# A change to a kernel

A Trainium2 kernel in Tile. Each change is traced through the code before it is run; then its result is given, and at the end why.

## The inputs

From the reference program:

~~~python
D_MODEL = 1024
BATCH = 1
SEQ = 512
DEPTH = 1
CHUNK = 64
Q_BLOCK = 128
D_A = D_MODEL // 2
N_A = 64
H_A = D_A // N_A
LORA_W = max(32, int(round(1.8 * D_A ** 0.5 / 32)) * 32)
LORA_A = max(32, int(round(1.8 * D_A ** 0.5 / 32)) * 32)
LORA_G = max(32, int(round(0.6 * D_A ** 0.8 / 32)) * 32)
LNX_EPS = 64e-5
D_B = D_MODEL // 2
HD_B = 64
H_B = D_B // HD_B
D_FF = ((8 * D_MODEL // 3 + 255) // 256) * 256
RMS_EPS = 1e-6
SHIFT_COLS = 3 * D_A + LORA_W + LORA_A + LORA_G
FOX_COLS = 3 * D_B + H_B
IN_COLS = SHIFT_COLS + FOX_COLS + 2 * D_MODEL
kernel_name = "rwkv7_fox_gated_macaron_block"
_drawn_inputs = setup_inputs
def setup_inputs(seed: int = 0) -> dict:
    key = jax.random.key(seed)
    ks = jax.random.split(key, 28)
    L = DEPTH
    f32 = jnp.float32
    def nrm(k, shape, scale):
        return jax.random.normal(k, shape, f32) * scale
    def gain(k, shape):
        return 1.0 + 0.05 * jax.random.normal(k, shape, f32)
    return {
        "x": nrm(ks[0], (BATCH, SEQ, D_MODEL), 1.0),
        "ffn1_norm": gain(ks[1], (L, D_MODEL)),
        "ffn1_w1": nrm(ks[2], (L, D_MODEL, D_FF), D_MODEL ** -0.5),
        "ffn1_w3": nrm(ks[3], (L, D_MODEL, D_FF), D_MODEL ** -0.5),
        "ffn1_w2": nrm(ks[4], (L, D_FF, D_MODEL), D_FF ** -0.5),
        "mix_norm": gain(ks[5], (L, D_MODEL)),
        "w_in": nrm(ks[6], (L, D_MODEL, IN_COLS), D_MODEL ** -0.5),
        "shift_mu": jax.random.uniform(ks[7], (L, SHIFT_COLS), f32),
        "rwkv_w0": jax.random.uniform(ks[8], (L, D_A), f32, -6.5, -1.5),
        "rwkv_w_up": nrm(ks[9], (L, LORA_W, D_A), 0.5 * LORA_W ** -0.5),
        "rwkv_a0": nrm(ks[10], (L, D_A), 0.1),
        "rwkv_a_up": nrm(ks[11], (L, LORA_A, D_A), LORA_A ** -0.5),
        "rwkv_g_up": nrm(ks[12], (L, LORA_G, D_A), LORA_G ** -0.5),
        "rwkv_k_k": 0.85 + 0.05 * jax.random.normal(ks[13], (L, D_A), f32),
        "rwkv_k_a": gain(ks[14], (L, D_A)),
        "rwkv_r_k": nrm(ks[15], (L, H_A, N_A), 0.1),
        "rwkv_lnx_g": gain(ks[16], (L, D_A)),
        "rwkv_lnx_b": nrm(ks[17], (L, D_A), 0.02),
        "rwkv_proj": nrm(ks[18], (L, D_A, D_MODEL), D_A ** -0.5),
        "fox_f_bias": 2.0 + 0.5 * jax.random.normal(ks[19], (L, H_B), f32),
        "fox_q_norm": gain(ks[20], (L, HD_B)),
        "fox_k_norm": gain(ks[21], (L, HD_B)),
        "fox_proj": nrm(ks[22], (L, D_B, D_MODEL), D_B ** -0.5),
        "w_out": nrm(ks[23], (L, D_MODEL, D_MODEL), D_MODEL ** -0.5),
        "ffn2_norm": gain(ks[24], (L, D_MODEL)),
        "ffn2_w1": nrm(ks[25], (L, D_MODEL, D_FF), D_MODEL ** -0.5),
        "ffn2_w3": nrm(ks[26], (L, D_MODEL, D_FF), D_MODEL ** -0.5),
        "ffn2_w2": nrm(ks[27], (L, D_FF, D_MODEL), D_FF ** -0.5),
        "final_norm": gain(jax.random.fold_in(key, 99), (D_MODEL,)),
    }
def setup_inputs(seed=0):
    import zlib
    import numpy as np
    out = dict(_drawn_inputs(seed))
    spreads = {}
    factors = {'rwkv_w_up': 8.0,
     'rwkv_a0': 5.371,
     'rwkv_k_k': 4.188,
     'rwkv_k_a': 3.855,
     'rwkv_lnx_g': 4.191,
     'rwkv_lnx_b': 8.0,
     'fox_q_norm': 7.86,
     'fox_k_norm': 8.0,
     'ffn2_norm': 3.047}
    for name, (base, spread) in spreads.items():
        noise = np.random.default_rng([zlib.crc32(name.encode()), seed]).standard_normal(out[name].shape)
        drawn = base * np.exp(spread * noise) if base else spread * noise
        out[name] = __import__('jax').numpy.asarray(drawn.astype(out[name].dtype))
    for name, factor in factors.items():
        out[name] = (out[name] * factor).astype(out[name].dtype)
    return out
~~~

## The kernel

This version passes the check below. Parts that the changes do not touch are left out, as marked.

~~~python
import math
from contextlib import ExitStack
import concourse.bass as bass
import concourse.tile as tile
from concourse import mybir
from concourse.masks import make_identity
from concourse._compat import with_exitstack
F32 = mybir.dt.float32
F32R = mybir.dt.float32r
BF16 = mybir.dt.bfloat16
AF = mybir.ActivationFunctionType
ALU = mybir.AluOpType
AX = mybir.AxisListType
PSUM = bass.MemoryType.PSUM
DRAM = bass.MemoryType.DRAM
P = 128
T = 512
D = 1024
KD = D // P
# ... lines 20 to 22 left out
NP = DA // P
C = 32
NC = T // C
# ... lines 26 to 32 left out
PAR_Q, PAR_K, PAR_F = 66, 67, 68
PAR_N = 69
PAD = 32
COL_W = 3 * DA
COL_G = COL_W + 64
COL_Q = COL_W + 160
COL_KF = COL_Q + 512
# ... lines 40 to 50 left out
):
    nc = tc.nc
    dve, act, pool, pe = nc.vector, nc.scalar, nc.gpsimd, nc.tensor
    cp = ctx.enter_context(tc.tile_pool(name="cp", bufs=1))
    xp = ctx.enter_context(tc.tile_pool(name="xp", bufs=1))
    wp = ctx.enter_context(tc.tile_pool(name="wp", bufs=2))
    tp = ctx.enter_context(tc.tile_pool(name="tp", bufs=4))
    pm = ctx.enter_context(tc.tile_pool(name="pm", bufs=2, space=PSUM))
    pr = ctx.enter_context(tc.tile_pool(name="pr", bufs=3, space=PSUM))
    pf = ctx.enter_context(tc.tile_pool(name="pf", bufs=3, space=PSUM))
    dp = ctx.enter_context(tc.tile_pool(name="dp", bufs=1, space=DRAM))
    def bank(name, pool_=None):
        pool_ = pool_ or pm
        return pool_.tile([P, T], F32, tag="b", name=name)
    def tmp(name, shape=(P, T), dt=F32, tag="t", **kw):
        return tp.tile(list(shape), dt, tag=tag, name=name, **kw)
    ident = cp.tile([P, P], F32, name="ident")
# ... lines 68 to 83 left out
    epsr = cp.tile([P, 1], F32, name="epsr")
# ... lines 85 to 90 left out
    sel = cp.tile([P, 8], F32, name="sel")
    def load_raw(aps, kt, n, raw=None, keep=False):
        if raw is None:
            raw = wp.tile([P, kt, n], F32, tag="raw", name="raw", bufs=4)
        for c0, src in aps:
            got = nc.sync.dma_start(raw[:, :, c0:c0 + src.shape[1]],
                                    src.rearrange("(k p) c -> p k c", p=P))
            if keep:
                tc.keep_in_program_order(got)
        return raw
    def split_w(raw, kt, n, eng=None, own=None):
        if own is None:
            hi = wp.tile([P, kt, n], F32R, tag="whi", name="whi", bufs=2)
            lo = wp.tile([P, kt, n], F32R, tag="wlo", name="wlo", bufs=2)
        elif isinstance(own, int):
            hi, lo = [xp.tile([P, kt, n], F32R, tag=f"x{i}{own}", name=f"own{i}{own}") for i in "hl"]
        else:
            hi, lo = own
        act.copy(hi[:], raw[:])
        (eng or dve).tensor_tensor(lo[:], raw[:], hi[:].bitcast(F32), op=ALU.subtract)
        return hi, lo
    def load_w(aps, kt, n, eng=None, own=None, keep=False):
        return split_w(load_raw(aps, kt, n, keep=keep), kt, n, eng, own)
    def mm3(ps, whi, wlo, xhi, xlo, first, last, keep=False):
# ... lines 115 to 130 left out
        for i, part in enumerate(parts):
# ... lines 132 to 146 left out
    class Norm:
        def __init__(s, gain):
            s.hi, s.lo, s.gain, s.n = [None] * KD, [None] * KD, gain, 0
            s.acc = None
            s.rstd = None
        def scale(s, c, eng=None):
# ... lines 153 to 162 left out
        def square(s, c, eng=None):
            if s.n == 0:
                s.acc = xp.tile([P, T], F32, tag="acc", name="acc", bufs=2)
                act.activation(s.acc[:], xT[c][:], AF.Square)
            else:
                sq = tmp("sq")
                act.activation(sq[:], xT[c][:], AF.Square)
                if s.n < KD - 1:
                    s.tail = (eng or pool).tensor_tensor(s.acc[:], s.acc[:], sq[:], op=ALU.add)
                else:
                    s.last = sq
            s.n += 1
# ... lines 175 to 183 left out
        def root(s):
            ln = tmp("rln")
            ln_act(ln[:], s.ps[:], bias=epsr[:, 0:1], scale=1.0 / D)
            s.rstd = xp.tile([P, T], F32, tag="rstd", name="rstd")
# ... lines 188 to 192 left out
        def cols(s, ps, whi, wlo, m, holes=(), ks=range(KD)):
# ... lines 194 to 200 left out
    def pc(i):
        return par[:, i:i + 1]
# ... lines 203 to 205 left out
    for _ in range(8):
# ... lines 207 to 211 left out
    with tc.tile_pool(name="x0", bufs=1) as x0:
        keep = tc.keep_in_program_order
# ... lines 214 to 229 left out
        def copy(c):
            keep(act.copy(xT[c][:], xtps[c][:]))
        def part(c, lo, eng=dve):
# ... lines 233 to 252 left out
        for _ in range(4):
# ... lines 254 to 314 left out
        for k in range(4, KD):
            for n in range(3):
                done = product(1, k, n)
        first.append([i.ins for i in (hi3, lo3, done)])
# ... lines 319 to 328 left out
    def f32(ap):
        return ap.bitcast(F32)
# ... lines 331 to 376 left out
    class Seven:
        def __init__(s, nrm, w1, w3, hp, store, place, own, area, both, half, mid, out):
            s.nrm, s.w, s.hp, s.store, s.place = nrm, (w1, w3), hp, store, place
            s.area, s.mid, s.out = area, mid, out
            s.S = area[:, 0:4 * T].rearrange("p (b n) -> p b n", n=T)
            s.bh, s.bl = [both[:, i * 2 * T:(i + 1) * 2 * T] for i in range(2)]
            s.dh, s.dl = [half[:, i * T:(i + 1) * T] for i in range(2)]
            s.tags = [f"e{j}" for j in range(2 * own)] + [f"h{i}{j}" for j in range(KF - 8 + own, KF) for i in "hl"]
            s.E = [[], [], [], []]
            s.ready = {}
            s.carry = [[], [], []]
# ... lines 388 to 427 left out
        def run(s, j, kind, nxt):
# ... lines 429 to 432 left out
            new = {}
# ... lines 434 to 478 left out
            rstd = s.nrm.rstd
# ... lines 480 to 485 left out
            if kind == "S":
# ... lines 487 to 508 left out
                ws = [s.flat(ah, 0, 4), s.bh[:, 0:T], s.bh[:, T:2 * T], s.flat(ah, 4, 8), s.flat(ch, 0, 4), s.dh, s.flat(ch, 4, 8)]
# ... lines 510 to 565 left out
        def last(s):
# ... lines 567 to 569 left out
    keep = tc.keep_in_program_order
    def ffn(nrm, w1, w3, w2, nxt, during=(), first=None, final=None, seven=None):
        with tc.tile_pool(name="hp", bufs=1) as hp:
            hh, hl, done = [], [], []
# ... lines 574 to 576 left out
            def place_h(j):
                got = []
                for i in "hl":
                    n = 2 * (j - 10) + (i == "l")
                    pool_, tag = (rtp, f"{seven['stream']}{n}") if 0 <= n < KD else (hp, f"h{i}{j}")
                    got.append(pool_.tile([P, T], F32R, name=f"h{i}{j}", tag=tag))
# ... lines 583 to 590 left out
            def evacuate():
                while done:
# ... lines 593 to 605 left out
                    rest = dve.tensor_tensor(lo[:], h[:], f32(hi[:]), op=ALU.subtract)
                    store(hi, lo)
                    if sv:
                        sv.end = [gate_, rest]
            sv = Seven(nrm, w1, w3, hp, store, place_h, seven["own"], *seven["places"](hp)) if seven else None
            for j in range(KF):
                c0 = j * P
                if sv and seven["from"] <= j < seven["to"]:
                    kinds = ["S" if i in seven["fast"] else "P" for i in (j, j + 1)]
                    if j == seven["from"]:
                        sv.ready[j] = {"p": [load_w([(0, w[0][:, c0:c0 + P])], KD, P) for w in (w1, w3)]}
                    sv.run(j, *kinds)
                    if j == seven["to"] - 1:
                        sv.last()
# ... lines 620 to 625 left out
                else:
                    pa = bank("pa", pf if early else pm)
                    pb = bank("pb", pr)
                    gates = []
                    got = sv.ready.pop(j)["p"] if sv and j in sv.ready else (None, None)
                    for ps, w, ready in ((pa, w1, got[0]), (pb, w3, got[1])):
                        with ExitStack() as order:
                            for i in behind if early else ():
                                order.enter_context(tc.issue_after(i))
                            mms = nrm.cols(ps[:], *(ready or load_w([(0, w[0][:, c0:c0 + P])], KD, P)), P, gates)
                        if early and w is w1:
                            with tc.issue_after(mms[-1].ins):
# ... lines 638 to 646 left out
                if j in during:
                    with tc.issue_after(pin.ins):
                        during[j]()
                done.append((j, pa, pb))
                if nrm.rstd is not None:
                    evacuate()
                for n in range(2):
                    if sv and j == seven["sums"][n]:
                        with ExitStack() as order:
                            for i in sv.end if first else ():
                                order.enter_context(tc.issue_after(i.ins))
# ... lines 658 to 663 left out
            for m in range(KD - (final is not None)):
                ps = bank("pd")
                for k0, kn in cuts:
                    wh, wl = load_w([(0, w2[0][k0 * P:(k0 + kn) * P, m * P:(m + 1) * P])], kn, P)
# ... lines 668 to 670 left out
                if sv:
                    o = tmp("fo")
                    dve.tensor_tensor(o[:], ps[:], nrm.rstd[:], op=ALU.mult)
                dve.scalar_tensor_tensor(xT[m][:], o[:], 0.5, xT[m][:], op0=ALU.mult, op1=ALU.add)
                nxt(m)
            if final is not None:
                m = KD - 1
                quarters = [(k0, min(4, KF - k0)) for k0 in range(0, KF, 4)]
                ws = [load_w([(0, w2[0][k0 * P:(k0 + kn) * P, m * P:(m + 1) * P])], kn, P, own=i)
                      for i, (k0, kn) in enumerate(quarters)]
                for h in range(2):
                    ps = bank("pd")
                    cols = slice(h * T // 2, (h + 1) * T // 2)
                    for (k0, kn), (wh, wl) in zip(quarters, ws):
# ... lines 685 to 688 left out
                    if sv:
                        o = tmp("fo")[:, 0:T // 2]
                        dve.tensor_tensor(o, ps[:, 0:T // 2], nrm.rstd[:, cols], op=ALU.mult)
                    dve.scalar_tensor_tensor(xT[m][:, cols], o, 0.5, xT[m][:, cols], op0=ALU.mult, op1=ALU.add)
                    final(h)
    mix = Norm(PAR_MIX)
    xsave = dp.tile([KD, P, T], F32, name="xsave")
    def mix_add(c):
        nc.gpsimd.dma_start(xsave[c], xT[c][:])
        mix.add(c)
    def early_places(hp):
        return (hp.tile([P, 4 * T], F32, name="wsum")[:], hp.tile([P, 4 * T], F32R, name="wtwo")[:],
                hp.tile([P, D], F32R, name="wone")[:], xp.tile([P, T], F32, name="mid", tag="acc", bufs=2)[:], tmp("gate")[:])
# ... lines 702 to 704 left out
    def win(c0, n=P):
        return [(0, W[:, c0:c0 + n])]
    nrm2 = Norm(PAR_FFN2)
    with ExitStack() as mx:
        rp = mx.enter_context(tc.tile_pool(name="rp", bufs=1))
        sctx = ExitStack()
        sp = sctx.enter_context(tc.tile_pool(name="sp", bufs=1))
        G = [[sp.tile([P, NC, 2, C], F32, name=f"G{p}{q}", tag=f"G{p}{q}") for q in range(2)] for p in range(NP)]
        BKs = [sp.tile([P, NC, 2, C], F32, name=f"BK{p}", tag=f"BK{p}") for p in range(NP)]
# ... lines 714 to 718 left out
        Tall = sp.tile([P, 2 * C * C], F32, name="Tall", tag="Tall")
        nka = rp.tile([P, NP], F32, name="nka")
        dve.tensor_scalar(nka[:], par[:, PAR_KA:PAR_KA + NP], -1.0, None, op0=ALU.mult)
        tiny = rp.tile([P, PAD], F32, name="tiny")
# ... lines 723 to 726 left out
        PC = rp.tile([P, NP, NC], F32, name="PC")
        def shifted(o, src, rows, mu):
            act.activation(o[0:rows, :], src[0:rows, :], AF.Copy, scale=omu[0:rows, mu - PAR_MU:mu - PAR_MU + 1])
            dve.scalar_tensor_tensor(o[0:rows, 1:T], src[0:rows, 0:T - 1], pc(mu)[0:rows, :], o[0:rows, 1:T],
                                     op0=ALU.mult, op1=ALU.add)
        mix.gather()
        psa, psg = bank("pl"), bank("pl")
        mms = mix.cols(psa[0:72, :], *load_w([(0, W[:, COL_W:COL_W + 64]), (64, W[:, COL_F:COL_F + 8])], KD, 72), 72)
        wg = load_w(win(COL_G, 96), KD, 96)
        with tc.issue_after(mms[-1].ins):
            mms = mix.cols(psg[0:96, :], *wg, 96, ks=range(2))
        with tc.issue_after(mms[-1].ins):
            total = mix.sums()
        with tc.issue_after(total.ins):
            mix.cols(psg[0:96, :], *wg, 96, ks=range(2, KD))
        mix.root()
        tc.keep_in_program_order(act.preload_act_table_set("sigmoid_and_others"))
        rc = rp.tile([P, NB], F32, name="rc")
        rps = bank("rct", pr)
        for b in range(NB):
            pe.transpose(rps[:, b * P:(b + 1) * P], mix.rstd[:, b * P:(b + 1) * P], ident[:])
        dve.tensor_copy(rc[:], rps[:, 0:T:P])
        la = rp.tile([P, T], F32, name="la", tag="la")
        lg = tmp("lg")
        lgsave = dp.tile([96, T], F32, name="lgsave")
        fz = la
        def normed(ps, rows=P):
            u = tmp("u")
            dve.tensor_tensor(u[0:rows, :], ps[0:rows, :], mix.rstd[0:rows, :], op=ALU.mult)
            return u
        u = normed(psa, 72)
        shifted(la, u, 64, PAR_MUA)
        dve.tensor_scalar(fz[64:72, :], u[64:72, :], pc(PAR_F)[64:72, :], None, op0=ALU.add)
        u = normed(psg, 96)
        shifted(lg, u, 96, PAR_MUG)
        act.activation(la[0:32, :], la[0:32, :], AF.Tanh)
# ... lines 763 to 765 left out
        act.copy(lw[q0], la[q0, :])
        act.copy(lw[q2], la[q0, :])
        dve.tensor_tensor(lw[q1], la[q0, :], f32(lw[q0]), op=ALU.subtract)
        act.copy(lx[q1], la[q1, :])
        act.copy(lx[q0], la[q1, :])
        dve.tensor_tensor(lx[q2], la[q1, :], f32(lx[q1]), op=ALU.subtract)
# ... lines 772 to 774 left out
        for p in range(NP):
            za.append((zslots[2 * p], zslots[2 * p + 1]))
            for i, (w_, x_, par0, o) in enumerate(((uw, lw, PAR_W0, zslots[2 * p]), (ux, lx, PAR_A0, zslots[2 * p + 1]))):
                ps = bank("pz", (pr, pf)[i])
                pe.matmul(ps[:], w_[0:96, p * P:(p + 1) * P], x_[0:96, :], start=True, stop=True)
                tc.keep_in_program_order(act.activation(o, ps[:], AF.Sigmoid, bias=pc(par0 + p)))
# ... lines 781 to 784 left out
        t2 = pctx.enter_context(tc.tile_pool(name="t2", bufs=1, side="right"))
        cmask = t2.tile([P, T], F32, name="cmask")
        pool.memset(cmask[:], 1.0)
        pool.memset(cmask[:].rearrange("p (c t) -> p c t", t=C)[:, :, 0:1], 0.0)
        Ld = dp.tile([P, C, C], F32, name="Ld")
        Td = dp.tile([P, C, C], F32, name="Td")
# ... lines 791 to 793 left out
        ch = lambda t: t[:].rearrange("p (c t) -> p c t", t=C)
        alt = {"Pi": Tall[:, 0:T], "kk": Tall[:, T:2 * T], "Pp": Tall[:, 2 * T:2 * T + NC * (C + 1)]}
        def prep(name, p, n=T):
            if p % 2 == 0:
                return alt[name]
            t = t2.tile([P, n], F32, name=name, tag=name)
            return t[:]
        def work(name, dt=F32):
            late = name in ("kka", "rk", "bon")
            return t2.tile([P, T], dt, name=name, tag="sb" if late else "sa", bufs=3 if late else 5)
        def column(c0, p, o, mu):
            ps = bank("pk")
            mms = mix.cols(ps[:], *load_w(win(c0 + p * P), KD, P), P)
            u = t2.tile([P, T], F32, name="u", tag="u", bufs=3)
            dve.tensor_tensor(u[:], ps[:], mix.rstd[:], op=ALU.mult)
# ... lines 809 to 811 left out
        def plain_gate(m):
            ps = bank("pgt")
            mms = mix.cols(ps[:], *load_w(win(COL_GA + m * P), KD, P), P)
            g = xp.tile([P, T], F32, tag="acc", name="gs", bufs=2)
            if m < NP:
                dve.tensor_tensor(g[:], ps[:], mix.rstd[:], op=ALU.mult)
            else:
                act.copy(g[:], ps[:])
            nc.gpsimd.dma_start(gsave[m], g[:])
            return mms
        def step(p):
            if p % 3 == 0:
                k, r = spare[2], spare[3]
            else:
                k, r = [t2.tile([P, T], F32, name=f"{n}{p}")[:] for n in "kr"]
# ... lines 827 to 831 left out
            act.activation(kk[:], k[:], AF.Copy, scale=pc(PAR_KK + p))
            sq = work("ksq")
            act.activation(sq[:], kk[:], AF.Square)
            hi, lo = work("khi", F32R), work("klo", F32R)
            split(hi[:], lo[:], sq[:])
            t = work("kt")
            act.activation(t[:], a[:], AF.Identity, bias=nka[:, p:p + 1], scale=pc(PAR_KA + p))
            dve.scalar_tensor_tensor(k[:], t[:], 1.0, k[:], op0=ALU.add, op1=ALU.mult)
            dve.tensor_tensor_scan(cz[:], cmask[:], cz[:], initial=0.0, op0=ALU.mult, op1=ALU.add)
            Pp = prep("Pp", p, NC * (C + 1)).rearrange("p (c t) -> p c t", t=C + 1)
            pool.memset(Pp[:, :, 0:1], 1.0)
            Pi = prep("Pi", p)
            with tc.issue_after(logs.ins):
                act.activation(Pi[:], cz[:], AF.Exp, scale=DEC)
                act.activation(Pp[:, :, 1:C + 1], ch(cz), AF.Exp, scale=-DEC)
            pool.tensor_copy(PC[:, p, :], Pp[:, :, C])
            dve.tensor_tensor(BK[:, :, 1, :], ch(k), ch(Pi), op=ALU.mult)
            mms = column(0, p, r, 0)
            ps = bank("pn", pf)
            with tc.issue_after(mms[2].ins):
                pe.matmul(ps[:], bonesr[:], hi[:], start=True, stop=False)
                pe.matmul(ps[:], bonesr[:], lo[:], start=False, stop=True)
            rn = work("krn")
            act.activation(rn[:], ps[:], AF.Relu, bias=tiny[:, 1:2])
            with tc.issue_after(logs.ins):
                act.activation(rn[:], rn[:], AF.Ln, bias=tiny[:, 0:1])
            act.activation(rn[:], rn[:], AF.Exp, scale=-0.5)
            dve.tensor_tensor(kk[:], kk[:], rn[:], op=ALU.mult)
# ... lines 860 to 862 left out
            for q in range(2):
                s = slice(q * 64, (q + 1) * 64)
                dve.scalar_tensor_tensor(G[p][q][s, :, 0, :], ch(kk)[s], -1.0, Pp[s, :, 0:C],
                                         op0=ALU.mult, op1=ALU.mult)
            for q in range(2):
                s = slice(q * 64, (q + 1) * 64)
                dve.tensor_tensor(G[p][q][s, :, 1, :], ch(r)[s], Pp[s, :, 1:C + 1], op=ALU.mult)
            column(2 * DA, p, v, 8)
            mms = plain_gate(p)
            gps = [pr.tile([P, 8, 2, C], F32, tag="b", name="gp") for _ in range(2)]
            for a_ in range(2):
                with tc.issue_after(mms[5].ins):
# ... lines 875 to 881 left out
                for q in range(2):
                    g = (a_ + q) % 2
                    o = slice((1 - q) * 64, (2 - q) * 64)
                    dve.tensor_tensor(
                        G[p][q][o, g * 8:(g + 1) * 8].rearrange("p c a t -> p c (a t)"),
                        gps[g][o].rearrange("p c a t -> p c (a t)"),
                        gmask[o].rearrange("p a t -> p (a t)").unsqueeze(1).broadcast_to([64, 8, 2 * C]),
                        op=ALU.mult)
            for q in range(2):
                r0 = (1 - q) * 64
                un = (q * NP + p) * NC
                nc.gpsimd.dma_start(Ld[un:un + NC].rearrange("c s t -> s c t"), G[p][q][r0:r0 + C, :, 0, :])
                pool.memset(G[p][q][r0:r0 + C, :, 0, :], 0.0)
            rk = work("rk")
            dve.scalar_tensor_tensor(rk[:], r[:], pc(PAR_RK + p), k[:], op0=ALU.mult, op1=ALU.mult)
            ps = bank("pn", pr)
            hi, lo = work("rhi", F32R), work("rlo", F32R)
            split(hi[:], lo[:], rk[:])
            with tc.issue_after(gm.ins):
# ... lines 901 to 904 left out
            act.activation(bon[:], bon[:], AF.Identity, bias=pc(PAR_LB + p))
# ... lines 906 to 909 left out
        t2 = fctx.enter_context(tc.tile_pool(name="fx", bufs=1, side="right"))
        Lu = Ls[:].rearrange("p a b -> p (a b)").rearrange("p (s t) -> p s t", t=C)
        nc.gpsimd.dma_start(Lu, Ld[:])
        pool.memset(Tall[:], 0.0)
        TT = t2.tile([P, 2 * T], F32, tag="pt", name="TT")
        pool.memset(TT[:], 0.0)
        pool.memset(TT[:, 0:C * C:C + 1], 1.0)
        TT = TT[:].rearrange("p (a b) -> p a b", b=C)
        prod = t2.tile([P, C * C // 4], F32, name="prod", tag="tr", bufs=2)
        for t in range(C - 1):
            n, m = t + 1, C - 1 - t
            pv = prod[:, 0:n * m].rearrange("p (a b) -> p a b", b=m)
            dve.tensor_tensor(pv, TT[:, 0:n, t:t + 1].broadcast_to([P, n, m]),
                              Lu[:, t, n:C].unsqueeze(1).broadcast_to([P, n, m]), op=ALU.mult)
            inv = dve.tensor_tensor(TT[:, 0:n, n:C], TT[:, 0:n, n:C], pv, op=ALU.add)
        tw = nc.scalar.dma_start(Td[:], TT)
        Tb = Tall[:].rearrange("p (a c t) -> p a c t", a=2, c=NC)
        tv = Td[:].rearrange("(q i u) s t -> q i s u t", q=2, i=2)
        for i in range(2):
            for q in range(2):
                o = i * 64 + q * C
                (nc.scalar, nc.gpsimd)[q].dma_start(
                    Tb[o:o + C].rearrange("p a c t -> p (a c) t")[:, :, q * C:(q + 1) * C], tv[q, i])
        def heads():
            return [(p, q) for p in range(NP) for q in range(2)]
        def half(q):
            return slice(q * 64, (q + 1) * 64)
        def load_qk(p):
            both = []
            for c0, par0 in ((COL_Q, PAR_Q), (COL_KF, PAR_K)):
                o = t2.tile([P, T], F32, name=f"qk{c0}{p}", tag=f"qk{c0}{p}")
                ps = bank("pq")
                mix.cols(ps[:], *load_w(win(c0 + p * P), KD, P), P)
                act.copy(o[:], ps[:])
                both.append((o, par0))
            qks[p] = both
        def square_of(p, n):
# ... lines 947 to 966 stand in the diff
        vps = [bank(f"pv{b}", q_) for b, q_ in zip(range(NB), (pm, pm, pf, pf))]
        for kg, (wh, wl) in enumerate(vw):
            for b in range(NB):
                bs = slice(b * P, (b + 1) * P)
                for k in range(2):
                    kk = kg * 2 + k
                    mm3(vps[b][:], mix.hi[kk][:, bs], mix.lo[kk][:, bs], wh[:, k, :], wl[:, k, :],
                        kk == 0, kk == KD - 1)
        for b in range(NB):
            o = vts[b]
            act.activation(o[:], vps[b][:], AF.Copy, scale=rc[:, b:b + 1])
            vt.append(o)
        plain_gate(NP)
        plain_gate(NP + 1)
        load_qk(0)
        load_qk(1)
        ahead = plain_gate(NP + 2)[-1]
# ... lines 984 to 990 stand in the diff
            dve.scalar_tensor_tensor(nf[FR, :], fz[FR, :], 0.0, nf[FR, :], op0=ALU.min, op1=ALU.subtract)
            dve.tensor_tensor_scan(fz[FR, :], ones[FR, 0:1].broadcast_to([8, T]), nf[FR, :], initial=0.0, op0=ALU.mult, op1=ALU.subtract)
            for q in range(2):
                o = (1 - q) * 64
                pool.memset(f32(klc[q][:]), 0.0)
                dve.tensor_copy(klc[q][o:o + 8, :], fz[FR, :])
            for q in range(2):
# ... lines 998 to 1004 stand in the diff
        for q in range(2):
            pool.memset(Rs[0][half(q), :, q, :], 0.0)
            for i in range(4):
                o = (1 - q) * 64
                pool.memset(Rs[i][o:o + 32, :, q, :], 0.0)
# ... lines 1010 to 1015 stand in the diff
                keep(pe.transpose(vp[0:64, p].rearrange("p a b -> p (a b)"), vs[p][:, c * C:(c + 2) * C], ident[:]))
            bp = pr.tile([P, NP, 2, 64], F32, tag="b", name="bp")
# ... lines 1018 to 1048 stand in the diff
                s.at = {b: sum(c + 1 for c in s.bl[:j]) * P for j, b in enumerate(s.bl)}
                s.w = sum(b + 1 for b in s.bl) * P
            def logits(s):
                qa, kb, mx_ = pairs[s.p]
                s.lps = []
                for q in range(2):
                    lp = pf.tile([P, T], F32, tag="b", name="lp")
                    s.lps.append(lp)
                    for b in s.bl:
                        n, bs = (b + 1) * P, slice(b * P, (b + 1) * P)
                        l = lp[:, s.at[b]:s.at[b] + n]
                        keep(pe.matmul(l, qa[q][:, bs], kb[q][:, 0:n], start=True, stop=False))
                        keep(pe.matmul(l, qb[q][:, bs], klc[q][:, 0:n], start=False, stop=False))
                        keep(pe.matmul(l[:, b * P:n], identb[:], dmask[:], start=False, stop=True))
            def weights(s):
                for q in range(2):
                    pt, mx = pts[:, q], pairs[s.p][2][q]
                    for b in s.bl:
                        n, mb = (b + 1) * P, mx[:, b:b + 1]
# ... lines 1068 to 1087 stand in the diff
                    for k in range(b + 1):
                        o = s.at[b] + k * P
                        for q in range(2):
# ... lines 1091 to 1133 stand in the diff
            n = min(n, left[0])
# ... lines 1135 to 1147 stand in the diff
            xps = pr.tile([P, 2, 64], F32, tag="b", name="xps")
            for p, q in heads():
                o = (p // 2) * 64 + q * C
                keep(pe.matmul(xps[o:o + C, p % 2, :], G[p][q][:, c, 0, :], R[:, p, q, :], start=True, stop=True,
                               tile_position=(0, o)))
            Xs = sp.tile([P, 2, 64], F32, tag="Xs", name="Xs", bufs=2)
            dve.tensor_copy(Xs[:], xps[:])
            return Xs
# ... lines 1156 to 1163 stand in the diff
            R, Rn, Dt = Rs[c % 4], Rs[(c + 1) % 4], Ds[c % 4]
# ... lines 1165 to 1192 stand in the diff
                    keep(pe.matmul(sps[half(q), p, :], Dt[:, p, q, :], R[:, p, q, :], start=True, stop=True))
                for q in range(2):
                    decay = dve.tensor_tensor(Rn[half(q), :, q, :], sps[half(q)],
                                              PC[half(q), :, c:c + 1].broadcast_to([64, NP, 64]), op=ALU.mult)
# ... lines 1197 to 1210 stand in the diff
            wh, wl = w
            ps = bank("ppj")
            for k in range(NP):
                for n, (a, b) in enumerate(((wh, 0), (wh, 1), (wl, 0))):
                    keep(pe.matmul(ps[:], a[:, k, :], y[k][b], start=k == 0 and n == 0, stop=k == NP - 1 and n == 2))
            return ps
        def halves(tiles):
            return [t[:, i * 8:(i + 1) * 8].rearrange("p c a t -> p (c a t)") for t in tiles for i in range(2)]
        with tc.issue_after(qks["tanh"].ins):
            logs = act.preload_act_table_set("natural_log_exp_and_others")
        gslot = halves([g for gg in G for g in gg])
        tslot = [Tall[:, i * T:(i + 1) * T] for i in range(4)]
        ya = [duo(f"BK{p}", f"ya{p}", F32R) for p in range(NP)]
        ya = [[t[:, i] for i in range(2)] for t in ya]
        gup = gslot[10]
        nc.sync.dma_start(gup[0:96, :], rwkv_g_up[0])
        lg = gslot[11]
        nc.sync.dma_start(lg[0:96, :], lgsave[:])
        bons = gslot[12:16]
        for p in range(NP):
            nc.sync.dma_start(bons[p], bsave[p])
        parts = [[t2.tile([P, T], F32R, tag=f"{n}{q}", name=f"y{n}{q}")[:] for q in range(2)] for n in ("qa", "kb", "klc")]
        parts.append([rp.tile([P, T], F32R, tag="la", name="yla")[:], t2.tile([P, T], F32R, tag="qb1", name="yqb")[:]])
        for p in range(NP):
            split(*parts[p], vs[p])
        ybs = []
        for p in range(NP):
            o = vtp.tile([P, T], F32R, name=f"yh{p}", tag=f"vt{p}")
            l = t2.tile([P, T], F32R, name=f"yl{p}", tag=f"qk{COL_KF}{p}")
            split(o[:], l[:], yb[p][:])
            ybs.append((o[:], l[:]))
        def fox(m):
            g = gslot[m]
            nc.gpsimd.dma_start(g, gsave[KD + m])
            ps = proj(proj_w(m, fox_proj), ybs)
            dve.scalar_tensor_tensor(g, g, 1.0, ps[:], op0=ALU.add, op1=ALU.mult)
        ycs, sums, roots = [], [], []
        def centred(p, pool_):
            yc = bank("yc", pool_)
            for i in range(2):
                keep(pe.matmul(yc[:], center[:], parts[p][i], start=i == 0, stop=i == 1))
            ycs.append(yc)
        def squared(p):
            sq = gslot[8 + p % 2]
            act.activation(sq, ycs[p][:], AF.Square)
            sums.append(halved(sq))
        def summing(p):
            ps = bank("pg", pf)
            for i in range(2):
                keep(pe.matmul(ps[:], bonesr[:], sums[p][i][:], start=i == 0, stop=i == 1))
            rn = tslot[p]
            with tc.issue_after(logs.ins):
                act.activation(rn, ps[:], AF.Ln, bias=epsl[:, 0:1], scale=1.0 / 64)
                act.activation(rn, rn, AF.Exp, scale=-0.5)
        def normed_y(p):
            y = vs[p]
            dve.tensor_tensor(y, ycs[p][:], tslot[p], op=ALU.mult)
            dve.scalar_tensor_tensor(y, y, pc(PAR_LG + p), bons[p], op0=ALU.mult, op1=ALU.add)
            ps = bank("pg", pf)
# ... lines 1270 to 1273 left out
        for p in range(NP):
            centred(p, pr if p < 3 else pf)
# ... lines 1276 to 1288 left out
        def ahead_of(m):
            with tc.issue_after(squares.ins):
                rw.append(proj_w(m, rwkv_proj, own=m))
# ... lines 1292 to 1297 left out
        parted = normed_y(3)
# ... lines 1299 to 1304 left out
        slot = [h[:, i] for h in [duo(f"RD{p}", f"ga{p}") for p in range(NP)] for i in range(2)]
        for m in range(KD):
            nc.gpsimd.dma_start(slot[m], gsave[m])
            if NP <= m < NP + 3:
                dve.tensor_tensor(slot[m], slot[m], mix.rstd[:], op=ALU.mult)
        def late_tanh(m, behind):
            if m < NP + 3:
                with tc.issue_after(behind.ins):
                    act.activation(slot[m], slot[m], AF.Tanh, scale=0.5)
        for m in range(3):
            late_tanh(m, parted)
        rtp = ctx.enter_context(tc.tile_pool(name="xr2", bufs=1, side="right"))
# ... lines 1317 to 1323 left out
        for m in range(KD):
# ... lines 1325 to 1328 left out
            ms.append((mh[m], ml[m]))
            late_tanh(m + 3, split(*ms[m], g))
        for m in range(KD):
            wh, wl = load_w([(0, w_out[0][:, m * P:(m + 1) * P])], KD, P)
            ps = bank("pw")
# ... lines 1334 to 1338 left out
    fp = ctx.enter_context(tc.tile_pool(name="fin", bufs=1, side="right"))
# ... lines 1340 to 1344 left out
    def after():
        fin["fg"] = fp.tile([P, D], F32, name="fg", tag="fg")
        nc.gpsimd.dma_start(fin["fg"][:], final_norm.unsqueeze(0).broadcast_to([P, D]))
        fin["O"] = [fp.tile([P, NB, D // 2], F32, name=f"O{i}", tag=f"O{i}") for i in range(2)]
        fin["acc"] = fp.tile([P, T], F32, name="facc", tag="facc")
        fin["sq7"] = fp.tile([P, T], F32, name="sq7", tag="sq7")
        fin["fr"] = fp.tile([P, 44], F32, name="fr", tag="fr")
    def tokens(m, b0, nb):
        ps = pr.tile([P, nb, P], F32, tag="b", name="ot")
        for b in range(nb):
            pe.transpose(ps[:, b, :], xT[m][:, (b0 + b) * P:(b0 + b + 1) * P], ident[:])
        ms_ = slice(m * P, (m + 1) * P)
        dve.tensor_tensor(fin["O"][m // 4][:, b0:b0 + nb, m % 4 * P:(m % 4 + 1) * P], ps[:], fin["fg"][:, ms_].unsqueeze(1).broadcast_to([P, nb, P]), op=ALU.mult)
    def almost(m):
        if m == 0:
            tc.keep_in_program_order(act.preload_act_table_set("natural_log_exp_and_others"))
            act.activation(fin["acc"][:], xT[m][:], AF.Square)
        else:
            sq = tmp("osq")
            act.activation(sq[:], xT[m][:], AF.Square)
            pool.tensor_tensor(fin["acc"][:], fin["acc"][:], sq[:], op=ALU.add)
        tokens(m, 0, NB)
    def final(h):
        m, b0 = KD - 1, 2 * h
        hs = slice(b0 * P, (b0 + 2) * P)
        act.activation(fin["sq7"][:, hs], xT[m][:, hs], AF.Square)
        ps = bank("os", pf)
        for b in (b0, b0 + 1):
            for t, st in ((fin["acc"], True), (fin["sq7"], False)):
                pe.matmul(ps[:, b:b + 1], t[:, b * P:(b + 1) * P], ones[:, 0:1], start=st, stop=not st)
        tokens(m, b0, 2)
        r = fin["fr"][:, b0:b0 + 2]
        act.activation(r, ps[:, b0:b0 + 2], AF.Ln, bias=epsr[:, 0:1], scale=1.0 / D)
        act.activation(r, r, AF.Exp, scale=-0.5)
        for b, c, e in ((b0, 0, dve), (b0 + 1, 1, act), (b0, 1, dve), (b0 + 1, 0, dve)):
            o = fin["O"][c][:, b]
            if e is act:
                act.activation(o, o, AF.Copy, scale=fin["fr"][:, b:b + 1])
# ... lines 1383 to 1391 left out
def kernel(**inputs):
# ... lines 1393 to 1397 left out
    for name in _INS:
        a = np.ascontiguousarray(inputs[name])
        arrays[f"in_{name}_dram"] = a
        args.append(nc.dram_tensor(f"in_{name}_dram", a.shape, mybir.dt.from_np(a.dtype), kind="ExternalInput").ap())
# ... lines 1402 to 1406 left out
~~~

## The check

Each version is built for the chip and then run in the instruction-level simulator with its race detector on. The run must end, and the outputs must be finite and agree with the reference within bounds. A version can fail by a data race, a semaphore race, a deadlock, NaN or inf, wrong values, a read of memory that it has not written, or a refusal by the build. The simulator fills memory that was never written with NaN and refuses most reads of bytes that still belong to an earlier tile. Tile gives a tile its slot at its first write; tiles of one tag take their slots in the order in which the code first writes them, while other ready work may be reordered; a deadlock over slots is found when the kernel is built.

## Change 1, to the kernel above

~~~diff
--- before.py
+++ after.py
@@ -947,20 +947,26 @@
             o = qks[p][n][0]
             if p < NP // 2:
                 dve.tensor_tensor(o[:], o[:], mix.rstd[:], op=ALU.mult)
-            sq = tmp("qsq")
+            sq = tmp("qsq") if p else t2.tile([P, T], F32, name="qsq", tag=f"kb{n}")
             act.activation(sq[:], o[:], AF.Square)
             return halved(sq[:])
         def head_sum(p, n, part):
-            ps = bank("pq2")
+            ps = bank("pq2", None if p else pf)
             for i in range(2):
                 keep(pe.matmul(ps[:], bonesr[:], part[i][:], start=i == 0, stop=i == 1))
-            o, par0 = qks[p][n]
-            rn = tmp("qrn")
-            act.activation(rn[:], ps[:], AF.Ln, bias=epsr[:, 0:1], scale=1.0 / 64)
-            qks["last"] = act.activation(rn[:], rn[:], AF.Exp, scale=-0.5)
-            dve.scalar_tensor_tensor(o[:], o[:], pc(par0), rn[:], op0=ALU.mult, op1=ALU.mult)
-            qks[p][n] = o
-            qks["normed"] = qks.get("normed", 0) + 1
+            def rooted():
+                o, par0 = qks[p][n]
+                rn = tmp("qrn")
+                act.activation(rn[:], ps[:], AF.Ln, bias=epsr[:, 0:1], scale=1.0 / 64)
+                qks["last"] = act.activation(rn[:], rn[:], AF.Exp, scale=-0.5)
+                qks["normed"] = qks.get("normed", 0) + 1
+                def scaled():
+                    dve.scalar_tensor_tensor(o[:], o[:], pc(par0), rn[:], op0=ALU.mult, op1=ALU.mult)
+                    qks[p][n] = o
+                    qks["open"] = False
+                qks["open"] = p > 0
+                side.insert(0, (0.7, scaled))
+            return rooted
         qks = {}
         vw = [load_w([(0, W[k0 * P:(k0 + 2) * P, COL_VF:COL_VF + 512])], 2, 512, dve) for k0 in range(0, KD, 2)]
         vt = []
@@ -984,7 +990,7 @@
         klc = [t2.tile([P, T], F32R, name=f"klc{q}", tag=f"klc{q}") for q in range(2)]
         def forget():
             FR = slice(64, 72)
-            nf = tmp("nf", (72, T))
+            nf = t2.tile([P, T], F32, name="nf", tag="qa0")
             act.activation(nf[FR, :], fz[FR, :], AF.Abs)
             act.activation(nf[FR, :], nf[FR, :], AF.Exp, scale=-1.0)
             act.activation(nf[FR, :], nf[FR, :], AF.Ln, bias=onec[FR, 0:1])
@@ -998,7 +1004,7 @@
                 o = (1 - q) * 64
                 dve.tensor_tensor(klc[q][o + 32:o + 40, :], fz[FR, :], f32(klc[0][FR, :]), op=ALU.subtract)
         with tc.issue_after(inv.ins):
-            first_part = square_of(0, 0)
+            first_parts = [square_of(0, n) for n in range(2)]
             forget()
         RD = [sp.tile([P, 2, NP, 2, 64], F32, name=f"RD{i}", tag=f"RD{i}") for i in range(4)]
         Rs, Ds = [RD[i // 2][:, i % 2] for i in range(4)], [RD[2 + i // 2][:, i % 2] for i in range(4)]
@@ -1010,6 +1016,12 @@
                 pool.tensor_copy(Ds[i][half(q), :, q, :],
                                  ident[half(q), half(q)].unsqueeze(1).broadcast_to([64, NP, 64]))
         keep = tc.keep_in_program_order
+        class Kept:
+            def __init__(s, eng):
+                s.eng = eng
+            def __getattr__(s, name):
+                f = getattr(s.eng, name)
+                return lambda *a, **k: keep(f(*a, **k))
         def stage(c, keep=keep):
             vp = pr.tile([P, NP, 2, 64], F32, tag="b", name="vp")
             for p in range(NP):
@@ -1018,31 +1030,48 @@
             for p in range(NP):
                 keep(pe.transpose(bp[:, p].rearrange("p a b -> p (a b)"),
                                   BKs[p][:, c:c + 2].rearrange("p c a b -> p (c a b)"), ident[:]))
+            return vp, bp
+        def stage_v(c, vp):
             for j in range(2):
-                Rj, Dj = Rs[(c + j) % 4], Ds[(c + j) % 4]
                 for q in range(2):
                     o = 32 + (1 - q) * 64
-                    act.copy(Rj[o:o + 32, :, q, :], vp[j * C:(j + 1) * C, :, q, :])
-                    act.copy(Dj[half(1 - q), :, q, :], bp[half(j), :, q, :])
+                    act.copy(Rs[(c + j) % 4][o:o + 32, :, q, :], vp[j * C:(j + 1) * C, :, q, :])
+        def stage_b(c, bp):
+            for j in range(2):
+                for q in range(2):
+                    act.copy(Ds[(c + j) % 4][half(1 - q), :, q, :], bp[half(j), :, q, :])
         pts = t2.tile([P, 2, T], F32, tag="pt", name="pts")
         qb = [rp.tile([P, T], F32R, name="qb0", tag="la"), t2.tile([P, T], F32R, name="qb1", tag="qb1")]
         yb, pairs = [], {}
+        side = []
+        def flush(budget):
+            while side and budget > 0:
+                cost, do = side.pop(0)
+                do()
+                budget -= cost
         def operands(p):
-            qp, kp = qks[p]
             qa = [t2.tile([P, T], F32R, tag=f"qa{q}", name=f"qa{q}") for q in range(2)]
             kb = [t2.tile([P, T], F32R, tag=f"kb{q}", name=f"kb{q}") for q in range(2)]
-            for q in range(2):
-                h_, g_ = half(q), half(1 - q)
-                h = 2 * p + q
+            mx_ = [tp.tile([P, PAD], F32, tag=f"mx{q}", name=f"mx{q}", bufs=2) for q in range(2)]
+            pairs[p] = qa, kb, mx_
+            def high(q):
+                qp, h_ = qks[p][0], half(q)
                 act.copy(qa[q][h_, :], qp[h_, :])
-                dve.tensor_tensor(qa[q][g_, :], qp[h_, :], f32(qa[q][h_, :]), op=ALU.subtract)
+                act.copy(qb[q][h_, :], qp[h_, :])
+            def keys(q):
+                kp, h_, g_ = qks[p][1], half(q), half(1 - q)
                 dve.tensor_copy(kb[q][h_, :], kp[h_, :])
                 dve.tensor_copy(kb[q][g_, :], kp[h_, :])
+            def low(q):
+                qp, h_, g_ = qks[p][0], half(q), half(1 - q)
+                dve.tensor_tensor(qa[q][g_, :], qp[h_, :], f32(qa[q][h_, :]), op=ALU.subtract)
+                dve.tensor_copy(qb[q][g_, :], sel[g_, 2 * p + q:2 * p + q + 1].broadcast_to([64, T]))
+            def low_keys(q):
+                kp, h_ = qks[p][1], half(q)
                 dve.tensor_tensor(klc[q][h_, :], kp[h_, :], f32(kb[q][h_, :]), op=ALU.subtract)
-                act.copy(qb[q][h_, :], qp[h_, :])
-                dve.tensor_copy(qb[q][g_, :], sel[g_, h:h + 1].broadcast_to([64, T]))
-            mx_ = [tp.tile([P, PAD], F32, tag=f"mx{q}", name=f"mx{q}", bufs=2) for q in range(2)]
-            pairs[p] = qa, kb, mx_
+            for do, cost in ((high, 0.1), (keys, 0.9), (low, 1.1), (low_keys, 0.7)):
+                for q in range(2):
+                    side.append((cost, lambda do=do, q=q: do(q)))
         class Unit:
             def __init__(s, p, i):
                 s.p, s.i, s.bl = p, i, ((0, 1), (2,), (3,))[i]
@@ -1068,20 +1097,22 @@
                         l = s.lps[q][:, s.at[b]:s.at[b] + n]
                         dve.tensor_reduce(mb, l, axis=AX.X, op=ALU.max, negate=True)
                         act.activation(pt[:, s.at[b]:s.at[b] + n], l, AF.Exp, bias=mb, accum_out=mx[:, NB + b:NB + b + 1])
+            def scaled(s):
+                for q in range(2):
+                    pt, mx = pts[:, q], pairs[s.p][2][q]
                     sb_ = mx[:, NB + s.bl[0]:NB + s.bl[-1] + 1]
                     dve.reciprocal(sb_, sb_)
                     for b in s.bl:
                         v = pt[:, s.at[b]:s.at[b] + (b + 1) * P]
                         dve.tensor_scalar(v, v, mx[:, NB + b:NB + b + 1], None, op0=ALU.mult)
             def turned(s):
-                s.trs = []
                 for q in range(2):
-                    tpp = s.lps[q]
                     for k in range(s.w // P):
-                        keep(pe.transpose(tpp[:, k * P:(k + 1) * P], pts[:, q, k * P:(k + 1) * P], ident[:]))
-                    tr = t2.tile([P, T], F32, tag="tr", name="tr", bufs=2)
-                    act.copy(tr[:, 0:s.w], tpp[:, 0:s.w])
-                    s.trs.append(tr)
+                        keep(pe.transpose(s.lps[q][:, k * P:(k + 1) * P], pts[:, q, k * P:(k + 1) * P], ident[:]))
+            def copied(s):
+                s.trs = [t2.tile([P, T], F32, tag="tr", name="tr", bufs=2) for q in range(2)]
+                for q in range(2):
+                    act.copy(s.trs[q][:, 0:s.w], s.lps[q][:, 0:s.w])
             def values(s):
                 av, qp = s.lps[1], qks[s.p][0]
                 for j, b in enumerate(s.bl):
@@ -1091,43 +1122,49 @@
                             h = 2 * s.p + q
                             keep(pe.matmul(av[half(q), j * P:(j + 1) * P], vt[k][:, h * 64:(h + 1) * 64],
                                            s.trs[q][:, o:o + P], start=k == 0, stop=k == b))
+            def done(s):
+                av, qp = s.lps[1], qks[s.p][0]
                 dve.tensor_copy(qp[:, s.bl[0] * P:(s.bl[-1] + 1) * P], av[:, 0:len(s.bl) * P])
                 if s.i == 2:
                     yb.append(qp)
         units = [Unit(p, i) for p in range(NP) for i in range(3)]
         to_norm, parted, late = [], [], []
         tasks = [("qk", p, n) for p in (2, 3) for n in range(2)] + [("gate", n + NP + 3, 0) for n in range(9)]
-        def task_w(t):
+        def raw_of(t):
             c0 = (COL_Q, COL_KF)[t[2]] + t[1] * P if t[0] == "qk" else COL_GA + t[1] * P
-            return load_w(win(c0), KD, P)
+            return load_raw(win(c0), KD, P)
+        raws = [raw_of(t) for t in tasks[0:3]]
+        ws = [split_w(raws.pop(0), KD, P)]
         def tanhs():
             while late and qks["normed"] == 2 * NP:
                 m, g = late.pop(0)
-                with tc.issue_after(qks["last"].ins):
-                    qks["tanh"] = act.activation(g[:], g[:], AF.Tanh, scale=0.5)
+                qks["tanh"] = act.activation(g[:], g[:], AF.Tanh, scale=0.5)
                 nc.sync.dma_start(gsave[m], g[:])
         def wide():
-            w = task_w(tasks[0])
             for n, t in enumerate(tasks):
-                nw = task_w(tasks[n + 1]) if n + 1 < len(tasks) else None
+                w = ws.pop(0)
+                if n + 3 < len(tasks):
+                    raws.append(raw_of(tasks[n + 3]))
+                if n + 1 < len(tasks):
+                    side.insert(0, (1.25, lambda: ws.append(split_w(raws.pop(0), KD, P))))
                 ps = bank("pq" if t[0] == "qk" else "pgt")
                 for k in range(KD):
                     mm3(ps[:], w[0][:, k, :], w[1][:, k, :], mix.hi[k][:], mix.lo[k][:], k == 0, k == KD - 1, True)
                     if k < KD - 1:
                         yield
-                w = nw
-                if t[0] == "qk":
-                    o = t2.tile([P, T], F32, name=f"qk{t[2]}{t[1]}", tag=f"qk{(COL_Q, COL_KF)[t[2]]}{t[1]}")
-                    dve.tensor_tensor(o[:], ps[:], mix.rstd[:], op=ALU.mult)
-                    qks.setdefault(t[1], []).append((o, (PAR_Q, PAR_K)[t[2]]))
-                    to_norm.append(t[1:])
-                else:
-                    g = xp.tile([P, T], F32, tag="acc", name="gs", bufs=2)
-                    dve.tensor_tensor(g[:], ps[:], mix.rstd[:], op=ALU.mult)
-                    late.append((t[1], g))
-                    tanhs()
+                def evacuated(t=t, ps=ps):
+                    if t[0] == "qk":
+                        o = t2.tile([P, T], F32, name=f"qk{t[2]}{t[1]}", tag=f"qk{(COL_Q, COL_KF)[t[2]]}{t[1]}")
+                        dve.tensor_tensor(o[:], ps[:], mix.rstd[:], op=ALU.mult)
+                        qks.setdefault(t[1], []).append((o, (PAR_Q, PAR_K)[t[2]]))
+                        to_norm.append(t[1:])
+                    else:
+                        g = xp.tile([P, T], F32, tag="acc", name="gs", bufs=2)
+                        dve.tensor_tensor(g[:], ps[:], mix.rstd[:], op=ALU.mult)
+                        late.append((t[1], g))
+                        tanhs()
+                side.insert(0, (0.7, evacuated))
                 yield
-        stage(0, lambda i: i)
         products = wide()
         left = [KD * len(tasks)]
         def some(n):
@@ -1135,13 +1172,17 @@
             left[0] -= n
             for _ in range(n):
                 next(products)
-        def head_sums():
-            if parted:
-                head_sum(*parted.pop())
-            if to_norm:
+        def square():
+            if to_norm and not parted and not qks.get("open"):
                 t = to_norm.pop(0)
                 parted.append((*t, square_of(*t)))
-            tanhs()
+        def head_sums():
+            if not parted:
+                return None
+            return head_sum(*parted.pop(0))
+        v0, b0 = stage(0, lambda i: i)
+        stage_v(0, v0)
+        stage_b(0, b0)
         some_of = [(3, 1, 3)] * 16
         def read(c):
             R = Rs[c % 4]
@@ -1156,8 +1197,9 @@
         places = (1, 2, 3, 5, 6, 7, 9, 10, 11, 12, 13, 14)
         def unit(n):
             return units[places.index(n)] if n in places else None
-        parted.append((0, 0, first_part))
-        to_norm.append((0, 1))
+        dve, act = Kept(nc.vector), Kept(nc.scalar)
+        parted.extend((0, n, part) for n, part in enumerate(first_parts))
+        to_norm.extend([(1, 0), (1, 1)])
         with tc.issue_after(ahead.ins):
             Xs = read(0)
         for c in range(NC):
@@ -1165,28 +1207,40 @@
             cs = slice(c * C, (c + 1) * C)
             u, v = unit(c - 1), unit(c)
             n = some_of[c]
-            if c % 2 == 0 and c + 2 < NC:
-                stage(c + 2)
+            new = c % 2 == 0 and c + 2 < NC
+            if new:
+                vp, bp = stage(c + 2)
+            flush(3)
+            square()
             some(n[0])
+            if new:
+                stage_v(c + 2, vp)
             if u:
                 u.turned()
             else:
-                head_sums()
+                ends = [head_sums() for _ in range(max(1, len(parted)))]
             ups = pr.tile([P, 2, 64], F32, tag="b", name="ups")
             for p in range(NP):
                 h = half(p // 2)
                 keep(pe.matmul(ups[h, p % 2, :], Tb[h, p % 2, c, :], Xs[h, p % 2, :], start=True, stop=True))
+            if u:
+                u.copied()
             for i in range(2):
                 act.copy(R[64:96, 2 * i:2 * i + 2, 0, :], ups[64 * i:64 * i + 32])
                 act.copy(R[0:32, 2 * i:2 * i + 2, 1, :], ups[64 * i + 32:64 * i + 64])
             some(n[1])
-            if c in (1, 4, 8, 12):
-                operands((1, 4, 8, 12).index(c))
+            if not u:
+                for end in ends:
+                    if end:
+                        end()
+            flush(1000 if v and v.i == 0 else 1.4)
             if v:
                 v.logits()
                 v.weights()
             some(n[2])
-            head_sums()
+            if new:
+                stage_b(c + 2, bp)
+            ends = head_sums()
             if c + 1 < NC:
                 sps = pr.tile([P, NP, 64], F32, tag="b", name="sps")
                 for p, q in heads():
@@ -1197,14 +1251,22 @@
             yps = pr.tile([P, NP, C], F32, tag="b", name="yps")
             for p, q in heads():
                 keep(pe.matmul(yps[half(q), p, :], R[:, p, q, :], G[p][q][:, c, 1, :], start=True, stop=True))
+            if v:
+                v.scaled()
             act.copy(V4[:, :, cs], yps[:])
             if u:
                 u.values()
+            if ends:
+                ends()
             if c + 1 < NC:
                 Xs = read(c + 1)
-            if c == 0:
-                with tc.issue_after(decay.ins):
-                    to_norm.extend([(1, 0), (1, 1)])
+            if u:
+                u.done()
+            tanhs()
+            if c in (0, 3, 7, 11):
+                operands((0, 3, 7, 11).index(c))
+        flush(1000)
+        dve, act = nc.vector, nc.scalar
         def proj_w(m, wt, own=None):
             return load_w([(0, wt[0][:, m * P:(m + 1) * P])], NP, P, own=own, keep=wt is rwkv_proj or m > 3)
         def proj(w, y):
~~~

### Trace

1. The diff, hunk by hunk.
 - `square_of`: for pair 0 the square goes to `t2` tag `kb{n}` instead of a `tmp`.
 - `head_sum`: its PSUM bank comes from `pf` for pair 0 and from `pm` otherwise. The Ln/Exp moves into `rooted`, and the DVE multiply into `scaled`, which is put at the front of `side`.
 - `forget`: `nf` moves to tag `qa0`, [P, T]. Both squares of pair 0 are made up front.
 - `Kept` wraps an engine so that every call is kept in program order. `stage` is split into PE transposes, `stage_v` and `stage_b`.
 - `operands` becomes eight queued pieces. `flush(budget)` drains `side`.
 - `Unit` gains `scaled`, `copied` and `done`.
 - `wide`: raws are loaded three tasks ahead, the weight split and the evacuation of the task's `pm` bank are queued in `side`.
 - Loop: new order of calls, `dve, act = Kept(...)`, restored after `flush(1000)`.

2. `nf` at tag `qa0`. Only rows 64:72 are written (`act.activation(nf[FR, :], ...)`) and only `FR` is read. Its 512 columns of F32 are the bytes of a `qa0` tile. The later `qa` tiles are first written in `high`, in the loop, after `forget` has been traced. The same holds for `kb{n}`: its readers are `act.activation` and `halved`, both before the loop. The body of `halved` is left out. This closes with no growth in space.

3. The names. `side` is defined before the first `rooted` call, `ws` and `raws` before `wide` starts, and `keep` before `head_sum` is called. `qks["tanh"].ins` needs `keep` to return its argument. `stage(0, lambda i: i)` passes an identity in its place, which agrees with that but does not prove it.

4. `raw` has 4 slots. Three raws are loaded, the first is split, and task 0 adds the raw of task 3, so three are live. Task n adds n+3 while n+1 and n+2 wait, three again. `whi` has 2: the split for task n+1 is queued once task n has begun, when the tiles of n-1 have had their last matmul traced. Both close.

5. `pr`, 3 slots, at c=0. `read(0)` makes `xps`, copied at once to `Xs`; `stage(2)` makes `vp` and `bp`. `stage_v` reads `vp` before `ups` is made, and `xps` is copied by then, so `ups` can take the slot of `xps`. `sps` comes after `stage_b(c + 2, bp)`. No slot is held by a later reader, so this closes.

6. `wide` by counting `next` calls. Each task yields after k=0..6, and once more after `side.insert(0, (0.7, evacuated))`, so a task takes 8 calls. `some_of` gives 3, 1, 3 per trip, 7 in all.
 Trip c=0: `flush(3)` finds `side` empty. `square()` does nothing because `parted` holds two entries. `some(3)` runs task 0, k=0..2, and queues split1. `u` is None, so two `head_sums()` run on pair 0, with banks in `pf`. `some(1)` runs k=3. Both `rooted` calls put `scaled` in front, so `side` = [scaled(0,1), scaled(0,0), split1]. `flush(1.4)` costs 0.7 + 0.7 and stops at zero. `some(3)` runs k=4..6. `head_sums()` returns None. `operands(0)` appends eight pieces.

7. Trip c=1, first half. `new` is False. `flush(3)` runs split1 (1.25), two `high` (0.1 each) and two `keys` (0.9 each), leaving -0.25. Left in `side`: low, low, low_keys, low_keys. Question: is `ws` ready for task 1? Split1 has just been run, so `ws.pop(0)` finds it.
 `square()`: `to_norm` is [(1,0),(1,1)], `parted` is empty and `open` is False, so (1,0) is squared and parted.
 `some(3)`: call 8 is task 0, k=7, and queues evacuated0. Call 9 starts task 1: `ps = bank("pq" ...)`, queues split2 and writes k=0. Call 10 writes k=1.
 Now `side` = [split2, evacuated0, low, low, low_keys, low_keys].

8. The `pm` slots at that point. `pm` has `bufs=2` and every `bank` there has tag `b`. Task 0's `ps` holds one slot: its reader `dve.tensor_tensor(o[:], ps[:], mix.rstd[:], op=ALU.mult)` is inside evacuated0, which has not run. Task 1's `ps` has two of its eight k-products and holds the other.
 `u = unit(0)`: 0 is not in `places`, so the else branch runs `ends = [head_sums() for _ in range(max(1, len(parted)))]`, that is `head_sum(1, 0, part)`. Its `bank("pq2", None if p else pf)` with p=1 falls to `pm`: a third bank of two. Its kept matmul is the first write, so it waits for the slot of task 0 or of task 1.

9. Can task 1's slot be released first? Its k=2..7 are kept on PE behind the head-sum matmul, and its evacuation is traced later still. No. Can task 0's? Only when evacuated0 has run on DVE.
 After `some(1)`, `end()` runs `rooted`: `act.activation(rn[:], ps[:], AF.Ln, ...)` reads the `pq2` bank, Exp follows, and `side.insert(0, (0.7, scaled))` goes in front. `side` = [scaled(1,0), split2, evacuated0, ...]. Then `flush(1000 if v and v.i == 0 ...)`, with v the first unit, drains in that order.
 `scaled` issues `dve.scalar_tensor_tensor(o[:], o[:], pc(par0), rn[:], ...)` through `Kept(nc.vector)`, and the multiply of evacuated0 goes through the same wrapper. DVE's kept order is therefore scaled(1,0), the split2 subtraction, then evacuated0.

10. Does that close a cycle? The `pq2` matmul waits for task 0's slot; the slot waits for evacuated0's read; that is kept behind scaled(1,0) on DVE; that reads `rn` from Exp, from Ln, from `ps` of `pq2`, written by the matmul. Every edge is printed except the inside of `keep_in_program_order`, whose name gives the order of kept instructions. The Trainium skill ("PSUM — Partial Sum Buffer") also leaves no way round the read: TensorE's results leave PSUM only by a VectorE or ScalarE copy. In the version before, the evacuation was issued directly inside `wide`, before `head_sums`, so task 0's bank was already free in program order.

11. Could a scheduler escape by reordering? The kept DVE order pins scaled(1,0) ahead of the evacuation, and banks of one tag are first written in code order. No reordering remains. Pair 0 avoided this at c=0 through `pf`, and only task 0 was open in `pm` there.

12. Remaining places. At c=2, `u` exists, so `head_sums` runs only after `flush(1.4)` and the pattern is different. The last trip: call 104 falls in c=14, evacuated12 is queued there and c=15 flushes it, with `flush(1000)` as a backstop. `pts` is written by unit v's `weights` after `turned` of u has read it. None of these precedes the fault at c=1.

13. Weighing: no space, dtype or unwritten-read fault shows up earlier. The finding is a cycle over the two `pm` slots at c=1, present on every schedule and met while the kernel is built. The forecast is a deadlock. The remaining doubt is how `keep_in_program_order` binds DVE instructions.

Verdict before the run: it deadlocks (chance of passing: 7 in 100).

### Result

The version deadlocked.

~~~text
DeadlockException: Deadlock detected!
Tile ga0_7060 (needed by I-7064, InstDMACopy from kernel.py::1369) is waiting for a slot of tag 'RD0' of pool 'sp' (bufs=1); all of that tag's slots are held by RD0_4848.
Tile ga2_7062 (needed by I-7068, InstDMACopy from kernel.py::1369) is waiting for a slot of tag 'RD2' of pool 'sp' (bufs=1); all of that tag's slots are held by RD2_4850.
Tile ga1_7061 (needed by I-7066, InstDMACopy from kernel.py::1369) is waiting for a slot of tag 'RD1' of pool 'sp' (bufs=1); all of that tag's slots are held by RD1_4849.
Tile ga3_7063 (needed by I-7072, InstDMACopy from kernel.py::1369) is waiting for a slot of tag 'RD3' of pool 'sp' (bufs=1); all of that tag's slots are held by RD3_4851.
Tile raw_5316 (needed by I-5317, InstDMACopy from kernel.py::96) is waiting for a slot of tag 'raw' (without tag= or offset=, a tile's tag is its name) of pool 'wp' (bufs=4); all of that tag's slots are held by raw_4877, raw_4922, raw_5037, raw_5169.
Tile pq2_5046 (needed by I-5047, InstMatmult from kernel.py::956) is waiting for a slot of tag 'b' of pool 'pm' (bufs=2); all of that tag's slots are held by pq_4924, pq_5039.
If the tiles on a line above must be live at the same time, raise bufs= for their tag or give some of them another tag.
  line 1465, in kernel: with tile.TileContext(nc, schedule_with_timeline_sim=True) as tc:
~~~

## Trying a fix

Steps 8 to 10 found it: pq2_5046 is head_sum(1, 0), held out by pq_4924 and pq_5039. At c=6, calls 48 and 49 set the same trap for head_sum(3, 1). `head_sums` can issue the queued evacuation first; `pf` is full at c=6.

~~~diff
--- before.py
+++ after.py
@@ -1180,4 +1180,5 @@
             if not parted:
                 return None
+            flush(1.4)
             return head_sum(*parted.pop(0))
         v0, b0 = stage(0, lambda i: i)
~~~

At c=1 and c=6 `side` begins with a split (1.25) and an evacuation (0.7), so `flush(1.4)` runs both before the third bank is asked for. At c=6 the early evacuation holds a second `acc` tile before the tanhs, within its two slots. Every later split is still ready at its `ws.pop(0)`. Left-out helpers such as `halved`, and a fault that the deadlock hid, remain the risk; a pass is likely. Chance of passing: 80 in 100.

The patched version passed the check.

The pass bears out that issuing the evacuation before the head sum ends the wait; the patched version was not run on a chip. It cures the fault by keeping the read ahead of the new bank's first write. It gives up some deferral: at c=0 and c=4 `flush(1.4)` also brings queued pieces forward with no bank at stake. No run tested c=6 alone.

## Why change 1 failed

The rule comes from the code: with two slots, a third bank can be written only after the read that frees one of them, and that read must not be kept behind an instruction that needs the third bank. The kernel before the change was protected because `wide` issued the evacuating multiply directly, before `head_sums()`. The waits on `raw` and `RD0` to `RD3` are likely consequences.

On a chip. The build stops while the instructions are being ordered, so no program exists and nothing reaches a chip.

The trace in hindsight. Steps 8 to 10 decided it and hold: the third bank of `pm`, then `scaled` ahead of the evacuation on DVE. Step 13 left open how `keep_in_program_order` binds DVE instructions; the deadlock agrees with the order that steps 9 and 10 read into it. Recounted: 8 calls per task, `flush(3)` at c=1 ends at -0.25, and 13 tasks make 104 calls. Step 12 looked at c=2 and the last trip and passed over c=6, where the count of open banks comes out the same. Step 2 calls `act.activation` a reader of the `kb{n}` tile, but `act.activation(sq[:], o[:], AF.Square)` writes it and `halved` is the reader; the fault does not turn on this. The inside of `keep_in_program_order` and the body of `mm3` are left out; steps 9 and 10 relied on the name and the `True` argument.

To carry over. When the read that frees a PSUM bank is moved into a deferred queue, count the banks of that tag still open at each later allocation, in every trip, and check whether anything placed ahead of that read on a kept engine needs the newly requested bank.
